# Second layer norm: statistics, centring and the split of its work between ScalarE, VectorE and GpSimd

A Trainium2 kernel in raw Bass, reviewed for correctness before it was run.

## The reference

~~~python
import functools
import jax, jax.numpy as jnp
from jax import lax
import numpy as np
D_MODEL = 2048
BATCH = 1
SEQ = 256
DEPTH = 1
DEC_BATCH = 8
DEC_SEQ = 4
PAST_LEN = 2048
PAGE_SIZE = 128
N_META = 16
ATTN_WIDTH = D_MODEL // 2
N_HEADS = 8
HEAD_DIM = ATTN_WIDTH // N_HEADS
N_KV_HEADS = 4
ROT_DIM = HEAD_DIM // 4
N_IDX_HEADS = 8
IDX_DIM = 64
IDX_ROT_DIM = IDX_DIM // 4
TOPK_MAX = 256
POOL_WIDTH = D_MODEL - ATTN_WIDTH
POOL_WINDOWS = (2, 4, 8, 16)
POOL_GROUP = POOL_WIDTH // len(POOL_WINDOWS)
POOL_CTX = max(POOL_WINDOWS) - 1
MIX_WIDTH = ATTN_WIDTH + POOL_WIDTH
D_FF = 5632
CONV_WIDTH = 3
ROPE_THETA = 500000.0
Q_BLOCK = 128
LN_EPS = 1e-5
DEEPNORM_ALPHA = (2.0 * DEPTH) ** 0.25
DEEPNORM_BETA = (8.0 * DEPTH) ** -0.25
IN_SIZES = (N_HEADS * HEAD_DIM, N_KV_HEADS * HEAD_DIM, N_KV_HEADS * HEAD_DIM,
            N_IDX_HEADS * IDX_DIM, IDX_DIM, N_IDX_HEADS, POOL_WIDTH)
IN_WIDTH = sum(IN_SIZES)
IN_OFFSETS = tuple(int(o) for o in np.cumsum(IN_SIZES)[:-1])
kernel_name = "hymba_dsa_pool_convffn_deepnorm_step"
def layer_norm(x, g, b):
    xf = x.astype(jnp.float32)
    mu = jnp.mean(xf, axis=-1, keepdims=True)
    var = jnp.mean(jnp.square(xf - mu), axis=-1, keepdims=True)
    y = (xf - mu) * lax.rsqrt(var + LN_EPS) * g.astype(jnp.float32) + b.astype(jnp.float32)
    return y.astype(x.dtype)
def rope_partial(x, pos, rot_dim):
    half = rot_dim // 2
    inv_freq = ROPE_THETA ** (-jnp.arange(half, dtype=jnp.float32) / half)
    ang = pos.astype(jnp.float32)[:, None] * inv_freq[None, :]
    cos = jnp.cos(ang)[:, None, :]
    sin = jnp.sin(ang)[:, None, :]
    xr = x[..., :rot_dim].astype(jnp.float32)
    x1, x2 = xr[..., :half], xr[..., half:]
    rot = jnp.concatenate([x1 * cos - x2 * sin, x2 * cos + x1 * sin], axis=-1).astype(x.dtype)
    return jnp.concatenate([rot, x[..., rot_dim:]], axis=-1)
def split_proj(x, w_in):
    h = jnp.einsum('btd,de->bte', x, w_in)
    B, T, _ = h.shape
    q, k, v, iq, ik, iw, p = jnp.split(h, IN_OFFSETS, axis=-1)
    return (q.reshape(B, T, N_HEADS, HEAD_DIM), k.reshape(B, T, N_KV_HEADS, HEAD_DIM),
            v.reshape(B, T, N_KV_HEADS, HEAD_DIM), iq.reshape(B, T, N_IDX_HEADS, IDX_DIM),
            ik, iw, p)
def index_scores(iq, iw, ik):
    s = jnp.einsum('bqhd,bsd->bqhs', iq, ik).astype(jnp.float32) * (IDX_DIM ** -0.5)
    w = iw.astype(jnp.float32) * (N_IDX_HEADS ** -0.5)
    return jnp.einsum('bqhs,bqh->bqs', jax.nn.relu(s), w)
def gather_rows(rows, idx):
    return jax.vmap(lambda r, i: r[i])(rows, idx)
def sparse_attend(q, k_sel, v_sel, valid):
    B, Q, H, Dh = q.shape
    kvh = k_sel.shape[3]
    qg = q.reshape(B, Q, kvh, H // kvh, Dh)
    s = jnp.einsum('bqgrd,bqkgd->bqgrk', qg, k_sel).astype(jnp.float32) * (Dh ** -0.5)
    s = jnp.where(valid[:, :, None, None, :], s, -jnp.inf)
    p = jax.nn.softmax(s, axis=-1).astype(v_sel.dtype)
    o = jnp.einsum('bqgrk,bqkgd->bqgrd', p, v_sel)
    return o.reshape(B, Q, H * Dh)
def prompt_attention(q, k, v, iq, ik, iw, topk):
    B, T = q.shape[:2]
    nb = -(-T // Q_BLOCK)
    pad = nb * Q_BLOCK - T
    key_pos = jnp.arange(T)
    def to_blocks(a):
        a = jnp.pad(a, [(0, 0), (0, pad)] + [(0, 0)] * (a.ndim - 2))
        return a.reshape((B, nb, Q_BLOCK) + a.shape[2:]).swapaxes(0, 1)
    def one_block(args):
        qb, iqb, iwb, pb = args
        score = index_scores(iqb, iwb, ik)
        score = jnp.where(key_pos[None, None, :] <= pb[None, :, None], score, -jnp.inf)
        _, idx = lax.top_k(score, topk)
        valid = idx <= pb[None, :, None]
        return sparse_attend(qb, gather_rows(k, idx), gather_rows(v, idx), valid)
    blocks_pos = jnp.arange(nb * Q_BLOCK).reshape(nb, Q_BLOCK)
    out = lax.map(one_block, (to_blocks(q), to_blocks(iq), to_blocks(iw), blocks_pos))
    return out.swapaxes(0, 1).reshape(B, nb * Q_BLOCK, -1)[:, :T]
def sample_attention(q, k, v, iq, ik, iw, pos, cache_k, cache_v, cache_idx_k, page_table, topk):
    DB, Q = q.shape[:2]
    past_ik = cache_idx_k[page_table].reshape(DB, PAST_LEN, IDX_DIM)
    ik_all = jnp.concatenate([past_ik, ik.astype(past_ik.dtype)], axis=1)
    key_pos = jnp.arange(PAST_LEN + Q)
    score = index_scores(iq, iw, ik_all)
    score = jnp.where(key_pos[None, None, :] <= pos[None, :, None], score, -jnp.inf)
    _, idx = lax.top_k(score, topk)
    valid = idx <= pos[None, :, None]
    in_past = idx < PAST_LEN
    ip = jnp.minimum(idx, PAST_LEN - 1)
    phys = jax.vmap(lambda pt, pg: pt[pg])(page_table, ip // PAGE_SIZE)
    off = ip % PAGE_SIZE
    inew = jnp.clip(idx - PAST_LEN, 0, Q - 1)
    sel = in_past[..., None, None]
    k_sel = jnp.where(sel, cache_k[phys, off], gather_rows(k, inew).astype(cache_k.dtype))
    v_sel = jnp.where(sel, cache_v[phys, off], gather_rows(v, inew).astype(cache_v.dtype))
    return sparse_attend(q.astype(k_sel.dtype), k_sel, v_sel, valid)
def multiscale_pool(p_ext, pos):
    Q = pos.shape[0]
    n_ctx = p_ext.shape[1] - Q
    B, _, C = p_ext.shape
    cs = jnp.concatenate([jnp.zeros((B, 1, C), jnp.float32),
                          jnp.cumsum(p_ext.astype(jnp.float32), axis=1)], axis=1)
    hi = cs[:, n_ctx + 1:]
    x_self = p_ext[:, n_ctx:].astype(jnp.float32)
    outs = []
    for g, w in enumerate(POOL_WINDOWS):
        c0, c1 = g * POOL_GROUP, (g + 1) * POOL_GROUP
        lo = cs[:, n_ctx + 1 - w: n_ctx + 1 - w + Q, c0:c1]
        cnt = jnp.minimum(w, pos + 1).astype(jnp.float32)[None, :, None]
        outs.append((hi[:, :, c0:c1] - lo) / cnt - x_self[:, :, c0:c1])
    return jnp.concatenate(outs, axis=-1).astype(p_ext.dtype)
def conv_ffn(x, u_prefix, w_up, conv_w, conv_b, w_down):
    u = jnp.einsum('btd,de->bte', x, w_up)
    u_ext = jnp.concatenate([u_prefix.astype(u.dtype), u], axis=1)
    Q = u.shape[1]
    c = conv_b
    for j in range(CONV_WIDTH):
        c = c + conv_w[j] * u_ext[:, j:j + Q]
    gate, val = jnp.split(c, 2, axis=-1)
    h = jax.nn.silu(gate) * val
    return jnp.einsum('btf,fd->btd', h, w_down), u_ext[:, -(CONV_WIDTH - 1):]
def trunk_layer(x, pos, pool_prefix, conv_prefix, attend, w_in, w_pool, pool_scale, w_out,
                ln1_g, ln1_b, w_up, conv_w, conv_b, w_down, ln2_g, ln2_b):
    q, k, v, iq, ik, iw, p = split_proj(x, w_in)
    q = rope_partial(q, pos, ROT_DIM)
    k = rope_partial(k, pos, ROT_DIM)
    iq = rope_partial(iq, pos, IDX_ROT_DIM)
    ik = rope_partial(ik[:, :, None, :], pos, IDX_ROT_DIM)[:, :, 0]
    a = attend(q, k, v, iq, ik, iw).astype(x.dtype)
    p_ext = jnp.concatenate([pool_prefix.astype(p.dtype), p], axis=1)
    pooled = multiscale_pool(p_ext, pos)
    B, Q, _ = pooled.shape
    m = jnp.einsum('bqgc,gce->bqge', pooled.reshape(B, Q, len(POOL_WINDOWS), POOL_GROUP),
                   w_pool).reshape(B, Q, POOL_WIDTH) * pool_scale
    mix = jnp.einsum('bqm,md->bqd', jnp.concatenate([a, m], axis=-1), w_out)
    x = layer_norm(DEEPNORM_ALPHA * x + mix, ln1_g, ln1_b)
    f, conv_state = conv_ffn(x, conv_prefix, w_up, conv_w, conv_b, w_down)
    x = layer_norm(DEEPNORM_ALPHA * x + f, ln2_g, ln2_b)
    return x, k, v, ik, p_ext[:, -POOL_CTX:], conv_state
def setup_inputs(seed: int = 0) -> dict:
    key = jax.random.key(seed)
    ks = jax.random.split(key, 24)
    n_pages = PAST_LEN // PAGE_SIZE
    n_used = DEC_BATCH * n_pages
    n_phys = n_used + max(1, n_used // 4)
    nrm = jax.random.normal
    f32 = jnp.float32
    page_table = jax.random.permutation(ks[0], n_phys)[:n_used].reshape(DEC_BATCH, n_pages).astype(jnp.int32)
    return {
        "x_prompt": nrm(ks[1], (BATCH, SEQ, D_MODEL), f32),
        "x_sample": nrm(ks[2], (DEC_BATCH, DEC_SEQ, D_MODEL), f32),
        "cache_k": nrm(ks[3], (DEPTH, n_phys, PAGE_SIZE, N_KV_HEADS, HEAD_DIM), f32),
        "cache_v": nrm(ks[4], (DEPTH, n_phys, PAGE_SIZE, N_KV_HEADS, HEAD_DIM), f32),
        "cache_idx_k": nrm(ks[5], (DEPTH, n_phys, PAGE_SIZE, IDX_DIM), f32),
        "state_pool": nrm(ks[6], (DEPTH, DEC_BATCH, POOL_CTX, POOL_WIDTH), f32),
        "state_conv": nrm(ks[7], (DEPTH, DEC_BATCH, CONV_WIDTH - 1, 2 * D_FF), f32),
        "page_table": page_table,
        "meta_tokens": nrm(ks[8], (N_META, D_MODEL), f32),
        "w_in": nrm(ks[9], (DEPTH, D_MODEL, IN_WIDTH), f32) * D_MODEL ** -0.5,
        "w_pool": nrm(ks[10], (DEPTH, len(POOL_WINDOWS), POOL_GROUP, POOL_GROUP), f32) * POOL_GROUP ** -0.5,
        "pool_scale": 1.0 + 0.02 * nrm(ks[11], (DEPTH, POOL_WIDTH), f32),
        "w_out": nrm(ks[12], (DEPTH, MIX_WIDTH, D_MODEL), f32) * (MIX_WIDTH ** -0.5) * DEEPNORM_BETA,
        "ln1_g": 1.0 + 0.02 * nrm(ks[13], (DEPTH, D_MODEL), f32),
        "ln1_b": 0.01 * nrm(ks[14], (DEPTH, D_MODEL), f32),
        "w_up": nrm(ks[15], (DEPTH, D_MODEL, 2 * D_FF), f32) * D_MODEL ** -0.5,
        "conv_w": nrm(ks[16], (DEPTH, CONV_WIDTH, 2 * D_FF), f32) * CONV_WIDTH ** -0.5,
        "conv_b": 0.01 * nrm(ks[17], (DEPTH, 2 * D_FF), f32),
        "w_down": nrm(ks[18], (DEPTH, D_FF, D_MODEL), f32) * (D_FF ** -0.5) * DEEPNORM_BETA,
        "ln2_g": 1.0 + 0.02 * nrm(ks[19], (DEPTH, D_MODEL), f32),
        "ln2_b": 0.01 * nrm(ks[20], (DEPTH, D_MODEL), f32),
    }
def reference(x_prompt, x_sample, cache_k, cache_v, cache_idx_k, state_pool, state_conv, page_table,
              meta_tokens, w_in, w_pool, pool_scale, w_out, ln1_g, ln1_b, w_up, conv_w, conv_b,
              w_down, ln2_g, ln2_b):
    B, S, D = x_prompt.shape
    DB, QS, _ = x_sample.shape
    T = N_META + S
    xp = jnp.concatenate([jnp.broadcast_to(meta_tokens.astype(x_prompt.dtype)[None], (B, N_META, D)),
                          x_prompt], axis=1)
    xs = x_sample
    pos_p = jnp.arange(T)
    pos_s = PAST_LEN + jnp.arange(QS)
    topk_p = min(TOPK_MAX, S // 4)
    topk_s = min(TOPK_MAX, (PAST_LEN + QS) // 4)
    kp_l, vp_l, ikp_l, poolp_l, convp_l = [], [], [], [], []
    ks_l, vs_l, iks_l, pools_l, convs_l = [], [], [], [], []
    for l in range(DEPTH):
        lw = (w_in[l], w_pool[l], pool_scale[l], w_out[l], ln1_g[l], ln1_b[l],
              w_up[l], conv_w[l], conv_b[l], w_down[l], ln2_g[l], ln2_b[l])
        attend_p = functools.partial(prompt_attention, topk=topk_p)
        attend_s = functools.partial(sample_attention, pos=pos_s, cache_k=cache_k[l], cache_v=cache_v[l],
                                     cache_idx_k=cache_idx_k[l], page_table=page_table, topk=topk_s)
        xp, kp, vp, ikp, poolp, convp = trunk_layer(
            xp, pos_p, jnp.zeros((B, POOL_CTX, POOL_WIDTH), xp.dtype),
            jnp.zeros((B, CONV_WIDTH - 1, 2 * D_FF), xp.dtype), attend_p, *lw)
        xs, ks_, vs_, iks, pools, convs = trunk_layer(
            xs, pos_s, state_pool[l], state_conv[l], attend_s, *lw)
        kp_l.append(kp); vp_l.append(vp); ikp_l.append(ikp); poolp_l.append(poolp); convp_l.append(convp)
        ks_l.append(ks_); vs_l.append(vs_); iks_l.append(iks); pools_l.append(pools); convs_l.append(convs)
    y_prompt = xp[:, N_META:]
    return (y_prompt, xs,
            jnp.stack(kp_l), jnp.stack(vp_l), jnp.stack(ikp_l), jnp.stack(poolp_l), jnp.stack(convp_l),
            jnp.stack(ks_l), jnp.stack(vs_l), jnp.stack(iks_l), jnp.stack(pools_l), jnp.stack(convs_l))
_drawn_inputs = setup_inputs
def setup_inputs(seed=0):
    import zlib
    import numpy as np
    out = dict(_drawn_inputs(seed))
    spreads = {}
    factors = {'pool_scale': 23.284,
     'ln1_b': 5.338,
     'conv_b': 8.0,
     'ln2_g': 8.421,
     'ln2_b': 16.681,
     'cache_k': 5.223,
     'cache_v': 4.117,
     'cache_idx_k': 4.386}
    for name, (base, spread) in spreads.items():
        noise = np.random.default_rng([zlib.crc32(name.encode()), seed]).standard_normal(out[name].shape)
        drawn = base * np.exp(spread * noise) if base else spread * noise
        out[name] = __import__('jax').numpy.asarray(drawn.astype(out[name].dtype))
    for name, factor in factors.items():
        out[name] = (out[name] * factor).astype(out[name].dtype)
    return out
~~~

## The kernel before

This version passed the check below.

Parts that the change does not touch are left out, as marked.

~~~python
import numpy as np
import concourse.bass as bass
from concourse import mybir
from contextlib import ExitStack
D = 2048
META, SEQ, DB, DQ = 16, 256, 8, 4
TP = META + SEQ
TS = DB * DQ
T = TP + TS
NH, KVH, HD = 8, 4, 128
IH, ID = 8, 64
PAST, PAGE = 2048, 128
NPG = PAST // PAGE
NPAGES = DB * NPG
NPHYS = NPAGES + NPAGES // 4
TOPK_P = min(256, SEQ // 4)
TOPK_S = min(256, (PAST + DQ) // 4)
PW, WINS = 1024, (2, 4, 8, 16)
CTX = 15
DFF = 5632
THETA = 500000.0
EPS = 1e-5
ALPHA = 2.0 ** 0.25
SCALE = HD ** -0.5
NEG = float(np.finfo(np.float32).min)
FAR = 1.0e30
KB = D // 128
FB = DFF // 128
CK, CW = 2, 512
RING = 3
IKW = ID + IH
IQ0, IK0, Q0 = 0, 8, 10
KS, PS, VS = 26, 34, 50
MO, AO = 58, 74
NOUT = 4
UP0, NUP = 90, DFF // 256
DN0, NDN = UP0 + 8 * NUP, 4
DNC = FB // CK
END = DN0 + DNC * NDN
SL_IQ, SL_Q, SL_K, SL_P, SL_V, SL_M, SL_A, SL_UP = 0, 1, 3, 4, 6, 7, 11, 15
SL_DN = SL_UP + NUP
M0 = META - 2
NQ = T - M0
NY = T - META
PT = TP - M0
NW = NQ + 2
KR, VR, VP = 16, 16, 6
NSTEP, UNIT = 8, 4
SEG = 544
NSEG = 4 * SEG
P_EXT = CTX + TP + DB * (CTX + DQ)
PS0 = CTX + TP
P_OUT = PS0 - CTX
U_EXT = PT + DB * (2 + DQ) + 4
UO = PT + DB * (2 + DQ) - 2
PQ = ((14, 104, 66, 0), (64, 104, 168, 66), (168, 104, 272, 234))
KC = (0, 102, 200, 272)
NEW = T - KC[2]
TURNED = ((0, 66, 0, 50, 0), (66, 102, 0, 104, 50), (168, 66, 38, 66, 154),
          (234, 102, 0, 104, 220), (336, 98, 0, 104, 324), (434, 72, 32, 72, 428))
TURN = ((58, (0, 1)), (59, (2, 3)), (60, (4, 5)), (61, (6, 7)), (62, ()))
FILL = {0: (63, (8,)), 1: (None, (9,)), 2: (64, (10,)), 3: (None, (11,)), 4: (None, (12,)), 5: (None, (13,)),
        6: (65, (14,)), 7: (None, (15,)), 8: (66, (16,)), 9: (None, (17,)), 10: (None, (18,)), 11: (67, (19,)),
        12: (68, (20,)), 13: (None, (21,)), 14: (69, (22,)), 15: (None, (23,)), 16: (None, (24,)), 17: (None, (25,)),
        18: (70, (26,)), 19: (None, (27,)), 20: (71, (28,)), 21: (None, (29, 30)), 22: (None, (31,)), 23: (None, ())}
CENTRE = (range(1, KB), tuple(k for k in range(3, KB) if k != 7))
AFFINE = (4, 10, 14)
GATHERED = 11
FIRST_GATHERED = (8, 4)
YS = 3
X1_AT = {5: (0,), 6: (1,), 7: (2, 3), 8: (4,), 9: (5,), 14: (6,), 15: (7,), 16: (8, 9), 17: (10,),
         22: (11,), 23: (12,), 24: (13, 14), 25: (15,)}
HFIRST = 34
def h_block(k):
    return (k + HFIRST) % FB
def slot_of(n):
    return n % RING
def loads(n):
    return n // RING + 1
def key_page(j):
    step, b, i = j // 16, j // UNIT % 4, j % UNIT
    return NPG * (4 * (step // 4) + b) + 4 * (step % 4) + i
def units_after(i):
    twice = (9, 12, 15, 18, 21, 25)
    if i < 3 or i == 7 or i > 29:
        return range(0)
    first = i - 3 - (i > 7) + sum(d < i for d in twice)
    return range(first, first + 1 + (i in twice))
def layer(nc, xT, w_iq, w_ik, w_in, w_out, w_up, w_down, kT_cache, v_cache, ik_cache, pages,
          pool_ctx, conv_ctx, w_pool, pool_scale, ln1, ln2, conv_p,
          ident_c, e8_c, sel_c, new_c, rope_c, count_c,
          yT, kT_out, vT_out, ikT_out, pT_out, cT_out):
    f32, f32r, i32 = mybir.dt.float32, mybir.dt.float32r, mybir.dt.int32
    ALU, ACT, AX = mybir.AluOpType, mybir.ActivationFunctionType, mybir.AxisListType
    at = [-(-nc.sbuf_base // 32) * 32]
    def region(size):
# ... lines 97 to 108 left out
    v_ring_x = put("v_ring_x", [128, VR - VP, 512], f32, xr + 2 * NPG * 512 + 1024)
    ln_b = put("ln_b", [128, 9, NY], f32, xr)
    sq = put("sq", [128, KB, NQ], f32, xr + KB * T * 4)
    raw = put("raw", [128, RING, CK * CW])
    w_hi = put("w_hi", [128, RING, CK * CW], f32r)
    w_lo = put("w_lo", [128, RING, CK * CW], f32r)
    ident = put("ident", [128, 128])
    ones = put("ones", [128, 128])
    ln1_sb = put("ln1_sb", [128, 2, KB])
    ln2_sb = put("ln2_sb", [128, 2, KB])
    psc = put("psc", [128, 8])
    tiny = put("tiny", [128, 16])
    top8 = put("top8", [128, 8])
    sel_k = put("sel_k", [128, 8])
# ... lines 123 to 126 left out
    sel_sb = put("sel_sb", [128, 2, TS])
    ln_s = put("ln_s", [128, 12])
    wsel = put("wsel", [128, 2, TS])
    e8_at = region(512)
# ... lines 131 to 203 left out
    at[0] = second
    h_hi = put("h_hi", [128, FB, NY], f32r)
    h_lo = put("h_lo", [128, FB, NY], f32r)
    c_state = put("c_state", [128, 2 * FB, 18])
    f2 = at[0]
# ... lines 209 to 213 left out
    assert at[0] <= nc.sbuf_usable_end, at[0]
    z2 = put("z2", [128, KB, NY], f32, f2)
    assert f2 + KB * NY * 4 <= nc.sbuf_usable_end
    with ExitStack() as ctx:
        G = ctx.enter_context(nc.psum_tensor("G", [128, 4, 512], f32))
        A = ctx.enter_context(nc.psum_tensor("A", [128, 4, 512], f32))
        def sem(name):
            return ctx.enter_context(nc.semaphore(name))
# ... lines 222 to 256 left out
        shift_mm, shift_kept, shifted, prepared = sem("shift_mm"), sem("shift_kept"), sem("shifted"), sem("prepared")
        squared, part_mm, part_a, part_b, total_mm = sem("squared"), sem("part_mm"), sem("part_a"), sem("part_b"), sem("total_mm")
        z_gathered, sq_gathered = sem("z_gathered"), sem("sq_gathered")
        y_high, y_low = sem("y_high"), sem("y_low")
        u_ready, u_kept, gb_kept = sem("u_ready"), sem("u_kept"), sem("gb_kept")
        mean_kept, var_done, sd_done, rstd_kept, rstd_mm = (
            sem("mean_kept"), sem("var_done"), sem("sd_done"), sem("rstd_kept"), sem("rstd_mm"))
        centred, scaled, normed, normed_dve, x1_hi, x1_lo = (
            sem("centred"), sem("scaled"), sem("normed"), sem("normed_dve"), sem("x1_hi"), sem("x1_lo"))
# ... lines 266 to 343 left out
        def _(sp):
# ... lines 345 to 352 left out
            SPE = mybir.EngineType.SP
# ... lines 354 to 448 left out
            for k, n in [(k, 2) for k in range(0, KB - 2, 2)] + [(KB - 2, 1), (KB - 1, 1)]:
                by_dve = sum(b < k + n for b in AFFINE)
                sp.wait_ge(normed, k + n - by_dve)
                if by_dve:
                    sp.wait_ge(normed_dve, by_dve)
                sp.dma_start(yT[:, k:k + n, META:T], z2[:, k:k + n, :]).then_inc(rows_out, 16)
            sp.wait_ge(rows_out, 16 * (4 + KB // 2))
        @block.tensor
        def _(pe):
# ... lines 458 to 687 left out
            def prompt_scores(n):
                if n % 2 == 0 and n:
                    pe.wait_ge(pa_lo, n)
                for t0, rows, keys, col in PQ:
                    mm = pe.matmul(A[0:rows, 0, col:col + keys], q_t[:, n, t0:t0 + rows], k_t[:, n // 2, 0:keys],
                                   start=True, stop=True)
                mm.then_inc(pa_s, 1)
# ... lines 695 to 720 left out
            def value_turn(a):
                if a:
                    pe.wait_ge(v_kept, a)
                t0, t1 = (*KC[0:3], T)[a:a + 2]
                for h in range(KVH):
                    mm = pe.transpose(A[0:t1 - t0, 3, 128 * h:128 * h + 128], v_t[:, h, t0:t1], ident[:])
                mm.then_inc(v_turned, 1)
            def probs_turn(k):
# ... lines 729 to 829 left out
            def shift_sum(z, last_slab, round_):
                pe.wait_ge(g_free, 4 * last_slab + 1)
                pe.matmul(A[:, 0, 0:z.shape[2]], ones[:], z[:, 0, :], start=True, stop=True).then_inc(shift_mm, 1)
            def first_sums():
                pe.wait_ge(g_free, 4 * SL_UP)
                for acc, src, ready, squares_done, bank in ((1, z1q, z_gathered, 0, 1), (2, sq, sq_gathered, KB, 2)):
# ... lines 836 to 839 left out
                    for k in range(first, 16):
                        q = 32 * (k % 4)
                        mm = pe.matmul(A[q:q + 32, bank, 0:NQ], ones[:, 0:32], ln_a[:, acc] if k == first else src[:, k, :],
                                       start=k < first + 4, stop=k >= 12)
                    mm.then_inc(part_mm, 1)
            def first_spread():
                for bank, part, kept in ((3, 3, part_a), (0, 4, part_b)):
                    pe.wait_ge(kept, 1)
                    pe.matmul(A[:, bank, 0:NQ], ones[:], ln_a[:, part, :], start=True, stop=True).then_inc(total_mm, 1)
            def sums(z, tmp, slab, round_):
                n = z.shape[2]
                pe.wait_ge(z_gathered, 1 + GATHERED)
                pe.wait_ge(sq_gathered, 1 + GATHERED)
                pe.matmul(A[0:32, 1, 0:n], ones[:, 0:32], tmp[:, 1, :], start=True, stop=False)
                pe.matmul(A[32:64, 2, 0:n], ones[:, 0:32], tmp[:, 2, :], start=True, stop=False)
                for q in range(4):
                    pe.wait_ge(g_free, 4 * (slab + 3) + q + 1)
                    mm = pe.matmul(A[32 * q:32 * q + 32, 1, 0:n], ones[:, 0:32], z[:, 12 + q, :], start=q != 0, stop=True)
                mm.then_inc(part_mm, 1)
                for q in range(4):
                    pe.wait_ge(squared, KB * round_ + 12 + q + 1)
                    mm = pe.matmul(A[32 * q:32 * q + 32, 2, 0:n], ones[:, 0:32], tmp[:, 5 + q, :], start=q != 1, stop=True)
                mm.then_inc(part_mm, 1)
            def warm(count):
                for _ in range(count):
                    pe.matmul(G[:, 0, 0:128], ones[:], ones[:], start=True, stop=True)
            def totals(tmp, n, round_):
                pe.wait_ge(part_a, round_ + 1)
                pe.matmul(A[:, 3, 0:n], ones[:], tmp[:, 3, :], start=True, stop=True).then_inc(total_mm, 1)
                for a in range(2):
                    pe.wait_ge((part_a, part_b)[a], round_ + 1)
                    for i, t0 in enumerate((0, 128, n - 128)):
                        mm = pe.matmul(A[:, 0, 4 * a + i:4 * a + i + 1], tmp[:, 3 + a, t0:t0 + 128], ones[:, 0:1],
                                       start=True, stop=True)
                mm.then_inc(total_mm, 1)
                warm(2)
                pe.wait_ge(rstd_kept, 2)
                for i, t0 in enumerate((0, 128, 256)):
                    m = min(128, n - t0)
                    mm = pe.matmul(A[:, 1, t0:t0 + m], ln_s[:, 6 + i:7 + i].to_broadcast([128, 128]), ident[:, 128 - m:128],
                                   start=True, stop=True)
                mm.then_inc(rstd_mm, 1)
            z1q = z1[:, :, M0:T]
            for s in range(NOUT):
                for c in range(4):
                    chunk(AO + 4 * s + c, SL_A + s, CK * c, 0, 7, mix_parts, NQ)
                    if s == 1 and c == 0:
                        shift_sum(z1q, SL_A, 0)
            def y_parts(k):
                return y_hi[:, k], y_lo[:, k]
            for i in range(YS):
                for c in range(8):
                    if i == 0:
                        pe.wait_ge(y_low, CK * c + CK + 1)
                    chunk(UP0 + 8 * i + c, SL_UP + i, CK * c, 0, KB - 1, y_parts, NW)
                    if i == 0 and c == 0:
                        first_sums()
                    if i == 0 and c == 1:
                        first_spread()
            for i in range(YS, NUP):
                for c in range(8):
                    if i == YS:
                        pe.wait_ge(x1_lo, CK * c + CK)
                    chunk(UP0 + 8 * i + c, SL_UP + i, CK * c, 0, KB - 1, x_late, NQ)
            for s in range(NDN):
                for c in range(DNC):
                    if s == 0 and c == 0:
                        pe.wait_ge(h_split, 2 * NUP - 2)
                    if s == 0 and c == (2 * NUP - 2) // CK:
                        pe.wait_ge(h_split, 2 * NUP)
                    chunk(DN0 + DNC * s + c, SL_DN + s, CK * c, 0, FB - 1, h_parts, NY)
                    if s == 1 and c == 2:
                        shift_sum(z2, SL_DN, 1)
            sums(z2, ln_b, SL_DN, 1)
            totals(ln_b, NY, 1)
        @block.gpsimd
        def _(pool):
            PL = mybir.EngineType.Pool
            pool.memset(ones[:], 1.0).then_inc(preset, 1)
            pool.memset(tiny[:], EPS).then_inc(preset, 1)
            pool.memset(sc[:], NEG).then_inc(preset, 1)
            pool.memset(cand[:], 2.0).then_inc(preset, 1)
# ... lines 922 to 935 left out
            pool.wait_ge(p_acc, IH)
            for i, (t0, n, keys, col) in enumerate(PQ):
                view = p_score[0:n, col:col + keys]
                pool.affine_select(out=view, in_=view, pattern=[[-1, keys]], compare_op=ALU.is_ge,
                                   fill=NEG if i else -FAR, base=t0, channel_multiplier=1).then_inc(p_causal, 1)
            pool.wait_ge(late_in, 96)
            pool.wait_ge(p_raw, IH)
# ... lines 943 to 946 left out
            for u in range(1, 32, 2):
                load_value_unit(pool, PL, u)
            def centre(z, tmp, blocks, round_):
                pool.wait_ge(mean_kept, round_ + 1)
                for k in blocks:
                    pool.tensor_tensor(z[:, k], z[:, k], tmp[:, 0], ALU.subtract).then_inc(centred, 1)
            def gather(z, tmp):
                for k in range(1, 12):
                    if k < 4:
# ... lines 956 to 958 left out
                    if k > 1:
                        pool.wait_ge(z_gathered, k)
                    pool.tensor_tensor(tmp[:, 1], z[:, 0] if k == 1 else tmp[:, 1], z[:, k], ALU.add).then_inc(z_gathered, 1)
                    pool.wait_ge(squared, KB + k + 1)
                    if k > 1:
                        pool.wait_ge(sq_gathered, k)
                    pool.tensor_tensor(tmp[:, 2], tmp[:, 5] if k == 1 else tmp[:, 2], tmp[:, 5 + k % 4],
                                       ALU.add).then_inc(sq_gathered, 1)
            def conv_context(i):
# ... lines 968 to 976 left out
            pool.wait_ge(y_low, KB + 1)
            centre(z1[:, :, M0:T], ln_a, CENTRE[0], 0)
            for i in range(NUP):
                if i:
# ... lines 981 to 994 left out
            for k in range(KB):
                pool.tensor_tensor(z2[:, k], x_hi[:, k, META:T].bitcast(f32), x_lo[:, k, META:T].bitcast(f32),
                                   ALU.add).then_inc(residual, 1)
            gather(z2, ln_b)
            centre(z2, ln_b, CENTRE[1], 1)
        @block.scalar
        def _(act):
# ... lines 1002 to 1063 left out
            act.activation(wtok[0:104].rearrange("p a h -> p (a h)"), A[0:104, 1, 0:16], ACT.Copy,
                           scale=w_scale).then_inc(wtok_kept, 1)
            act.wait_ge(iq_roped, 4)
            for half in range(2):
# ... lines 1068 to 1111 left out
            def keep_exp(g):
                act.wait_ge(s_top, g + 1)
                act.activation(s_all[:, g, :], s_all[:, g, :], ACT.Exp, bias=stat[:, 12 + g:13 + g], scale=SCALE,
                               accum_out=stat[:, 14 + g:15 + g]).then_inc(s_exp, 1)
            def keep_map(g):
                if g == 0:
                    act.wait_ge(k_used, 30)
                for m in (2 * g, 2 * g + 1):
                    act.wait_ge(pool_mm, m + 1)
                    act.activation(m_hi[:, m, M0:T], A[:, 2 + m % 2, 0:NQ], ACT.Copy, scale=psc[:, m:m + 1]).then_inc(m_high, 1)
            for i in range(32):
                hi(KS + 2 + i)
# ... lines 1124 to 1184 left out
            def keep_mix(g):
                act.wait_ge(o_read, 5 * (g + 1))
                act.wait_ge(s_rsum, 1)
                act.activation(o_mix[:, g, :], A[:, 3, 128 * g:128 * g + 128], ACT.Copy,
                               scale=stat[:, 16 + g:17 + g]).then_inc(mix_kept, 1)
            for i, (f, units) in enumerate(TURN):
                if i < 4:
# ... lines 1192 to 1197 left out
                if i == 3:
                    act.wait_ge(pn_t, 1)
                    act.wait_ge(preset, 9)
                    act.activation(p_new[0:NEW].rearrange("p g t -> p (g t)"), A[0:NEW, 0, 0:256], ACT.Copy,
                                   scale=is_new[0:NEW, 0:1]).then_inc(pn_kept, 1)
                if i == 4:
                    keep_new(1)
# ... lines 1205 to 1216 left out
            for n in range(NH):
                act.wait_ge(pa_m, n + 1)
                for i, (t0, rows, keys, col) in enumerate(PQ):
                    act.activation(prob[0:rows, col:col + keys], prob[0:rows, col:col + keys], ACT.Exp,
                                   bias=tiny[0:rows, 3 + i:4 + i], scale=SCALE,
                                   accum_out=tiny[0:rows, 6 + i:7 + i]).then_inc(pa_e, 1)
                p, h = n // 2, n % 2
                fill(6 * p + 2 * h)
# ... lines 1225 to 1241 left out
                           A[:, 2, 0:256].rearrange("p (g m c) -> p g m c", g=2, m=NH), ACT.Copy).then_inc(sa_hi, 1)
            hi(75)
            def keep_shift(tmp, round_):
                act.wait_ge(shift_mm, round_ + 1)
                if round_:
                    act.wait_ge(residual, KB)
                act.activation(tmp[:, 0], A[:, 0, 0:tmp.shape[2]], ACT.Copy, scale=1.0 / 128).then_inc(shift_kept, 1)
            def first_squares(g):
                for k in range(4 * g, 4 * g + 4):
                    if g == 0:
                        act.wait_ge(shifted, k + 1)
                    else:
                        act.wait_ge(g_free, 4 * SL_A + k + 1)
                    act.activation(sq[:, k], z1q[:, k], ACT.Square).then_inc(squared, 1)
            def scaled_high(g):
                for k in range(4 * g, 4 * g + 4):
                    act.activation(y_hi[:, k, 0:NQ], z1q[:, k], ACT.Copy, scale=ln1_sb[:, 0, k:k + 1]).then_inc(y_high, 1)
            def x1_high(k):
                act.wait_ge(scaled, k + 1)
                act.activation(x_hi[:, k, M0:T], z1q[:, k], ACT.Identity, bias=ln1_sb[:, 1, k:k + 1]).then_inc(x1_hi, 1)
            def squares(g):
                if g:
                    act.wait_ge(sq_gathered, 4 * g)
                for q in range(4):
                    if g == 0:
                        act.wait_ge(shifted, 4 + q + 1)
                    else:
                        act.wait_ge(g_free, 4 * (SL_DN + g) + q + 1)
                    act.activation(ln_b[:, 5 + q], z2[:, 4 * g + q], ACT.Square).then_inc(squared, 1)
            def second_norm():
                act.wait_ge(part_mm, 3)
                act.activation(ln_b[:, 3], A[:, 1, 0:NY], ACT.Copy).then_inc(part_a, 1)
                act.wait_ge(total_mm, 3)
                act.activation(ln_b[:, 0], A[:, 3, 0:NY], ACT.Copy, scale=1.0 / (32 * D)).then_inc(mean_kept, 1)
                act.wait_ge(var_done, 2)
                act.activation(ln_s[:, 3:6], ln_s[:, 0:3], ACT.Sqrt, bias=tiny[:, 15:16]).then_inc(sd_done, 1)
                for k in range(KB):
                    if k in AFFINE:
                        continue
                    act.wait_ge(scaled, KB + k + 1)
                    act.activation(z2[:, k], z2[:, k], ACT.Identity, scale=ln2_sb[:, 0, k:k + 1],
                                   bias=ln2_sb[:, 1, k:k + 1]).then_inc(normed, 1)
            z1q = z1[:, :, M0:T]
            for f in range(AO, UP0):
                hi(f + 2)
                if f == AO + 4:
                    keep_shift(ln_a, 0)
                if f in (AO + 7, AO + 9, AO + 13):
                    first_squares((f - AO - 5) // 4)
                if f == AO + 3:
                    act.activation(y_hi[:, :, NQ:NW].rearrange("p k c -> p c k"), ln1_sb[:], ACT.Copy).then_inc(y_high, 1)
                if f in (AO + 8, AO + 10, AO + 14):
                    scaled_high((f - AO - 6) // 4)
                if f == AO + 13:
                    act.activation(tiny[:, 14:15], tiny[:, 15:16], ACT.Sqrt)
            first_squares(3)
            scaled_high(3)
            hi(UP0 + 2)
            hi(UP0 + 3)
            act.wait_ge(part_mm, 1)
            act.activation(ln_a[:, 3], A[:, 1, 0:NQ], ACT.Copy).then_inc(part_a, 1)
            hi(UP0 + 4)
            act.wait_ge(total_mm, 1)
            act.activation(ln_a[:, 0], A[:, 3, 0:NQ], ACT.Copy, scale=1.0 / (32 * D)).then_inc(mean_kept, 1)
            act.wait_ge(var_done, 1)
            act.activation(ln_a[:, 2], ln_a[:, 1], ACT.Sqrt, bias=tiny[:, 15:16]).then_inc(sd_done, 1)
            for c in range(5, 10):
                for k in X1_AT[c]:
# ... lines 1310 to 1315 left out
            def keep_up(i):
                for j in range(4):
# ... lines 1318 to 1324 left out
                    if i < YS:
                        act.activation(u_ext[:, j, 0:PT], conv[:, j, 0:PT], ACT.Identity, scale=-1.0,
                                       bias=w_gb[:, j, 1:2]).then_inc(act_own, 1)
                        act.activation(samples(u_ext[:, j, PT:PT + 6 * DB], 2 + DQ, 2, DQ),
                                       conv[:, j, PT:NQ].rearrange("p (b q) -> p b q", q=DQ), ACT.Identity, scale=-1.0,
                                       bias=w_gb[:, j, 1:2]).then_inc(u_kept, 1)
                    else:
                        act.activation(u_ext[:, j, 0:PT], G[:, j, 0:PT], ACT.Copy).then_inc(act_own, 1)
                        act.activation(samples(u_ext[:, j, PT:PT + 6 * DB], 2 + DQ, 2, DQ),
                                       G[:, j, PT:NQ].rearrange("p (b q) -> p b q", q=DQ), ACT.Copy).then_inc(g_free, 1)
            def first_tap(i, j):
# ... lines 1336 to 1344 left out
                act.activation(conv[:, j, 0:UO], u_ext[:, j, 0:UO], ACT.Identity,
                               scale=cp_sb[:, t, 0:1], bias=cp_sb[:, t, 3:4]).then_inc(conv_a, 1)
            def gate_silu(i):
                act.wait_ge(conv_v, i * 4 + 2)
                act.activation(conv[:, 0:2, 0:UO], conv[:, 0:2, 0:UO], ACT.Silu).then_inc(silu_done, 1)
            def gate_high(i):
                act.wait_ge(gated_done, i + 1)
                p = h_block(2 * i)
                act.activation(h_hi[:, p:p + 2, 0:SEQ], gated[:, :, 0:SEQ], ACT.Copy).then_inc(h_high, 1)
                act.activation(h_hi[:, p:p + 2, SEQ:NY].rearrange("p j (b q) -> p j b q", q=DQ),
                               gated[:, :, PT:PT + 6 * DB].rearrange("p j (b q) -> p j b q", q=6)[:, :, :, 0:DQ],
                               ACT.Copy).then_inc(h_high, 1)
# ... lines 1357 to 1382 left out
            for n in range(DN0 + 6, END):
                hi(n)
                c = n - DN0 - DNC
                if c == 6:
                    keep_shift(ln_b, 1)
                if c == 14:
                    squares(0)
                if c == DNC + 6:
                    squares(1)
                if c == 2 * DNC + 6:
                    squares(2)
                    act.activation(tiny[:, 14:15], tiny[:, 15:16], ACT.Sqrt)
            squares(3)
            second_norm()
        @block.vector
        def _(dve):
# ... lines 1399 to 1727 left out
            def prompt_soft(n):
                dve.wait_ge(pa_s, n + 1)
                if n:
                    dve.wait_ge(pa_t, n)
                for i, (t0, rows, keys, col) in enumerate(PQ):
                    then(dve.tensor_tensor_reduce(prob[0:rows, col:col + keys], A[0:rows, 0, col:col + keys],
                                                  p_score[0:rows, col:col + keys], 1.0, NEG, ALU.add, ALU.max,
                                                  tiny[0:rows, i:i + 1]))
                dve.tensor_scalar(tiny[0:104, 3:6], tiny[0:104, 0:3], -SCALE, None, ALU.mult).then_inc(pa_m, 1)
                dve.wait_ge(pa_e, 3 * n + 3)
                then(dve.reciprocal(tiny[0:104, 9:12], tiny[0:104, 6:9]))
                for i, (t0, rows, keys, col) in enumerate(PQ):
                    ins = dve.tensor_scalar(prob[0:rows, col:col + keys], prob[0:rows, col:col + keys],
                                            tiny[0:rows, 9 + i:10 + i], None, ALU.mult)
                ins.then_inc(pa_n, 1)
            def fill(i):
                f, _ = FILL[i]
                if f is not None:
                    lo(f + 2)
                    if f % 4 == 1:
                        keep_m(SL_M + (f - MO) // 4, f)
            for p in range(NH // 2):
                for h in range(2):
                    prompt_soft(2 * p + h)
                    fill(6 * p + 2 * h)
                    fill(6 * p + 2 * h + 1)
                for e, (c0, c1) in enumerate(((0, 154), (154, PT))):
                    dve.wait_ge(pa_hi, 2 * p + e + 1)
                    dve.tensor_tensor(a_lo[:, 2 * p:2 * p + 2, M0 + c0:M0 + c1],
                                      A[:, e, 0:2 * (c1 - c0)].rearrange("p (h c) -> p h c", h=2),
                                      a_hi[:, 2 * p:2 * p + 2, M0 + c0:M0 + c1].bitcast(f32),
                                      ALU.subtract).then_inc(pa_lo, 1)
                fill(6 * p + 4)
                fill(6 * p + 5)
            lo(74)
            dve.wait_ge(sa_hi, 1)
            dve.tensor_tensor(a_lo[:, :, TP:T].rearrange("p m (g c) -> p g m c", g=2),
                              A[:, 2, 0:256].rearrange("p (g m c) -> p g m c", g=2, m=NH),
                              a_hi[:, :, TP:T].rearrange("p m (g c) -> p g m c", g=2).bitcast(f32),
                              ALU.subtract).then_inc(sa_lo, 1)
            keep_m(SL_M + 3, 73)
            lo(75)
            z1q = z1[:, :, M0:T]
            def unshift(z, tmp, round_):
                dve.wait_ge(shift_kept, round_ + 1)
                for k in range(4):
                    dve.tensor_tensor(z[:, k], z[:, k], tmp[:, 0], ALU.subtract).then_inc(shifted, 1)
            def second_norm():
                dve.wait_ge(part_mm, 4)
                dve.tensor_copy(ln_b[:, 4], A[:, 2, 0:NY]).then_inc(part_b, 1)
                dve.wait_ge(mean_kept, 2)
                then(dve.tensor_tensor(z2[:, 0], z2[:, 0], ln_b[:, 0], ALU.subtract))
                dve.wait_ge(total_mm, 4)
                then(dve.tensor_scalar(ln_s[:, 0:3], A[:, 0, 0:3], 1.0 / (32 * D), None, ALU.mult))
                then(dve.tensor_tensor(ln_s[:, 0:3], ln_s[:, 0:3], ln_s[:, 0:3], ALU.mult))
                dve.scalar_tensor_tensor(out=ln_s[:, 0:3], in0=A[:, 0, 4:7], scalar=1.0 / (32 * D), in1=ln_s[:, 0:3],
                                         op0=ALU.mult, op1=ALU.subtract).then_inc(var_done, 1)
                then(dve.tensor_tensor(z2[:, 1], z2[:, 1], ln_b[:, 0], ALU.subtract))
                dve.wait_ge(sd_done, 2)
                dve.reciprocal(ln_s[:, 6:9], ln_s[:, 3:6]).then_inc(rstd_kept, 1)
                then(dve.tensor_tensor(z2[:, 2], z2[:, 2], ln_b[:, 0], ALU.subtract))
                dve.wait_ge(rstd_mm, 1)
                for k in range(KB):
                    if k in CENTRE[1]:
                        dve.wait_ge(centred, len(CENTRE[0]) + CENTRE[1].index(k) + 1)
                    elif k > 2:
                        then(dve.tensor_tensor(z2[:, k], z2[:, k], ln_b[:, 0], ALU.subtract))
                    dve.tensor_tensor(z2[:, k], z2[:, k], A[:, 1, 0:NY], ALU.mult).then_inc(scaled, 1)
                    if k - 1 in AFFINE:
                        dve.wait_ge(scaled, KB + k)
                        dve.tensor_scalar(z2[:, k - 1], z2[:, k - 1], ln2_sb[:, 0, k - 1:k], ln2_sb[:, 1, k - 1:k],
                                          ALU.mult, ALU.add).then_inc(normed_dve, 1)
            def scaled_low(k):
                dve.wait_ge(y_high, k + 2)
                dve.scalar_tensor_tensor(out=y_lo[:, k, 0:NQ], in0=z1q[:, k], scalar=ln1_sb[:, 0, k:k + 1],
                                         in1=y_hi[:, k, 0:NQ].bitcast(f32), op0=ALU.mult,
                                         op1=ALU.subtract).then_inc(y_low, 1)
            def x1_scale(k):
                if k:
                    dve.wait_ge(centred, k)
                dve.scalar_tensor_tensor(out=z1q[:, k], in0=z1q[:, k], scalar=ln1_sb[:, 0, k:k + 1], in1=A[:, 1, 0:NQ],
                                         op0=ALU.mult, op1=ALU.mult).then_inc(scaled, 1)
            def x1_rest(k):
                dve.wait_ge(x1_hi, k + 1)
                dve.scalar_tensor_tensor(out=x_lo[:, k, M0:T], in0=z1q[:, k], scalar=ln1_sb[:, 1, k:k + 1],
                                         in1=x_hi[:, k, M0:T].bitcast(f32), op0=ALU.add,
                                         op1=ALU.subtract).then_inc(x1_lo, 1)
            def unshift_partial(k):
                dve.wait_ge(shift_kept, 1)
                dve.wait_ge(g_free, 4 * SL_A)
                dve.tensor_tensor(z1q[:, k], z1q[:, k], ln_a[:, 0], ALU.subtract).then_inc(prepared, 1)
            def add_up(src, acc, blocks, done):
                for k in blocks:
                    ins = dve.tensor_tensor(ln_a[:, acc], src[:, 0] if k == 1 else ln_a[:, acc], src[:, k], ALU.add)
                    if k == FIRST_GATHERED[acc - 1]:
                        ins.then_inc(done, 1)
                    else:
# ... lines 1825 to 1874 left out
            for k in range(12, 16):
                scaled_low(k)
            dve.wait_ge(part_mm, 2)
            dve.tensor_copy(ln_a[:, 4], A[:, 2, 0:NQ]).then_inc(part_b, 1)
            lo(UP0 + 4)
            dve.wait_ge(mean_kept, 1)
            then(dve.tensor_tensor(ln_a[:, 1], ln_a[:, 0], ln_a[:, 0], ALU.mult))
            dve.wait_ge(total_mm, 2)
            dve.scalar_tensor_tensor(out=ln_a[:, 1], in0=A[:, 0, 0:NQ], scalar=1.0 / (32 * D), in1=ln_a[:, 1],
                                     op0=ALU.mult, op1=ALU.subtract).then_inc(var_done, 1)
            then(dve.tensor_tensor(z1q[:, 0], z1q[:, 0], ln_a[:, 0], ALU.subtract))
            dve.wait_ge(sd_done, 1)
            dve.reciprocal(A[:, 1, 0:NQ], ln_a[:, 2]).then_inc(rstd_kept, 1)
            dve.wait_ge(rstd_kept, 1)
# ... lines 1889 to 1926 left out
            def gate_low(i):
# ... lines 1928 to 1932 left out
                dve.tensor_tensor(hl[:, :, 0:SEQ], gated[:, :, 0:SEQ], hh[:, :, 0:SEQ],
                                  ALU.subtract).then_inc(h_split, 1)
                dve.tensor_tensor(hl[:, :, SEQ:NY].rearrange("p j (b q) -> p j b q", q=DQ),
                                  gated[:, :, PT:PT + 6 * DB].rearrange("p j (b q) -> p j b q", q=6)[:, :, :, 0:DQ],
                                  hh[:, :, SEQ:NY].rearrange("p j (b q) -> p j b q", q=DQ),
                                  ALU.subtract).then_inc(h_split, 1)
            for i in range(NUP):
# ... lines 1940 to 1958 left out
            def residual_shift(k):
                dve.wait_ge(shift_kept, 2)
                dve.wait_ge(residual, k + 1)
                dve.scalar_tensor_tensor(out=z2[:, k], in0=z2[:, k], scalar=ALPHA, in1=ln_b[:, 0],
                                         op0=ALU.mult, op1=ALU.subtract).then_inc(prepared, 1)
            done = DN0 + 6
            for s in range(NDN):
                end = DN0 + DNC * (s + 1)
                for n in range(done, min(end + 2, END)):
                    lo(n)
                    c = n - DN0 - DNC
                    if c == 7:
                        unshift(z2, ln_b, 1)
                    if c in (9, 11, 13):
                        for k in range(4 + 2 * (c - 9), 8 + 2 * (c - 9)):
                            residual_shift(k)
                done = end + 2
                for j in range(4):
                    k = 4 * s + j
                    wait_tile(dve, SL_DN + s, j, end - 1)
                    if s == 0:
                        dve.wait_ge(residual, k + 1)
                        dve.scalar_tensor_tensor(out=z2[:, k], in0=z2[:, k], scalar=ALPHA, in1=G[:, j, 0:NY],
                                                 op0=ALU.mult, op1=ALU.add).then_inc(g_free, 1)
                    else:
                        dve.wait_ge(prepared, 12 + k - 3)
                        dve.tensor_tensor(z2[:, k], G[:, j, 0:NY], z2[:, k], ALU.add).then_inc(g_free, 1)
            dve.wait_ge(g_free, 4 * (SL_DN + NDN))
            second_norm()
def constants():
# ... lines 1989 to 1999 left out
    pos = np.concatenate([np.arange(TP), PAST + np.tile(np.arange(DQ), DB)]).astype(f)
# ... lines 2001 to 2012 left out
def kernel(x_prompt, x_sample, cache_k, cache_v, cache_idx_k, state_pool, state_conv, page_table,
# ... lines 2014 to 2053 left out
    args = [nc.dram_tensor(f"in_{n}", v.shape, mybir.dt.from_np(v.dtype), kind="ExternalInput").ap()
            for n, v in ins.items()]
    args += [nc.dram_tensor(f"out_{n}", s, mybir.dt.float32, kind="ExternalOutput").ap() for n, s in outs.items()]
# ... lines 2057 to 2071 left out
~~~

## The change

The tail of the kernel is one dependent chain, and this version shortens the second layer norm in it. VectorE now keeps the partial sums and ScalarE the partial squares. VectorE centres blocks 0 to 3 straight from the totals in PSUM, without waiting for the SBUF copy of the mean, while GpSimd centres blocks 4 to 15. The per-token sum and sum of squares get separate PSUM banks and separate `total_mm` steps, so the variance starts earlier, and the factor 1/(32·D) moves into the Sqrt activation's scale.

~~~diff
--- before.py
+++ after.py
@@ -62,9 +62,9 @@
 FILL = {0: (63, (8,)), 1: (None, (9,)), 2: (64, (10,)), 3: (None, (11,)), 4: (None, (12,)), 5: (None, (13,)),
         6: (65, (14,)), 7: (None, (15,)), 8: (66, (16,)), 9: (None, (17,)), 10: (None, (18,)), 11: (67, (19,)),
         12: (68, (20,)), 13: (None, (21,)), 14: (69, (22,)), 15: (None, (23,)), 16: (None, (24,)), 17: (None, (25,)),
         18: (70, (26,)), 19: (None, (27,)), 20: (71, (28,)), 21: (None, (29, 30)), 22: (None, (31,)), 23: (None, ())}
-CENTRE = (range(1, KB), tuple(k for k in range(3, KB) if k != 7))
+CENTRE = (range(1, KB), range(4, KB))
 AFFINE = (4, 10, 14)
 GATHERED = 11
 FIRST_GATHERED = (8, 4)
 YS = 3
@@ -868,11 +868,11 @@
                 pe.matmul(A[:, 3, 0:n], ones[:], tmp[:, 3, :], start=True, stop=True).then_inc(total_mm, 1)
                 for a in range(2):
                     pe.wait_ge((part_a, part_b)[a], round_ + 1)
                     for i, t0 in enumerate((0, 128, n - 128)):
-                        mm = pe.matmul(A[:, 0, 4 * a + i:4 * a + i + 1], tmp[:, 3 + a, t0:t0 + 128], ones[:, 0:1],
+                        mm = pe.matmul((A[:, 0, i:i + 1], G[:, 1, i:i + 1])[a], tmp[:, 3 + a, t0:t0 + 128], ones[:, 0:1],
                                        start=True, stop=True)
-                mm.then_inc(total_mm, 1)
+                    mm.then_inc(total_mm, 1)
                 warm(2)
                 pe.wait_ge(rstd_kept, 2)
                 for i, t0 in enumerate((0, 128, 256)):
                     m = min(128, n - t0)
@@ -1268,14 +1268,14 @@
                     else:
                         act.wait_ge(g_free, 4 * (SL_DN + g) + q + 1)
                     act.activation(ln_b[:, 5 + q], z2[:, 4 * g + q], ACT.Square).then_inc(squared, 1)
             def second_norm():
-                act.wait_ge(part_mm, 3)
-                act.activation(ln_b[:, 3], A[:, 1, 0:NY], ACT.Copy).then_inc(part_a, 1)
+                act.wait_ge(part_mm, 4)
+                act.activation(ln_b[:, 4], A[:, 2, 0:NY], ACT.Copy).then_inc(part_b, 1)
                 act.wait_ge(total_mm, 3)
                 act.activation(ln_b[:, 0], A[:, 3, 0:NY], ACT.Copy, scale=1.0 / (32 * D)).then_inc(mean_kept, 1)
                 act.wait_ge(var_done, 2)
-                act.activation(ln_s[:, 3:6], ln_s[:, 0:3], ACT.Sqrt, bias=tiny[:, 15:16]).then_inc(sd_done, 1)
+                act.activation(ln_s[:, 3:6], ln_s[:, 0:3], ACT.Sqrt, bias=tiny[:, 15:16], scale=1.0 / (32 * D)).then_inc(sd_done, 1)
                 for k in range(KB):
                     if k in AFFINE:
                         continue
                     act.wait_ge(scaled, KB + k + 1)
@@ -1772,27 +1772,29 @@
                 dve.wait_ge(shift_kept, round_ + 1)
                 for k in range(4):
                     dve.tensor_tensor(z[:, k], z[:, k], tmp[:, 0], ALU.subtract).then_inc(shifted, 1)
             def second_norm():
-                dve.wait_ge(part_mm, 4)
-                dve.tensor_copy(ln_b[:, 4], A[:, 2, 0:NY]).then_inc(part_b, 1)
-                dve.wait_ge(mean_kept, 2)
-                then(dve.tensor_tensor(z2[:, 0], z2[:, 0], ln_b[:, 0], ALU.subtract))
+                def centre(k):
+                    then(dve.scalar_tensor_tensor(out=z2[:, k], in0=A[:, 3, 0:NY], scalar=-1.0 / (32 * D), in1=z2[:, k],
+                                                  op0=ALU.mult, op1=ALU.add))
+                dve.wait_ge(part_mm, 3)
+                dve.tensor_copy(ln_b[:, 3], A[:, 1, 0:NY]).then_inc(part_a, 1)
+                dve.wait_ge(total_mm, 3)
+                centre(0)
                 dve.wait_ge(total_mm, 4)
                 then(dve.tensor_scalar(ln_s[:, 0:3], A[:, 0, 0:3], 1.0 / (32 * D), None, ALU.mult))
-                then(dve.tensor_tensor(ln_s[:, 0:3], ln_s[:, 0:3], ln_s[:, 0:3], ALU.mult))
-                dve.scalar_tensor_tensor(out=ln_s[:, 0:3], in0=A[:, 0, 4:7], scalar=1.0 / (32 * D), in1=ln_s[:, 0:3],
-                                         op0=ALU.mult, op1=ALU.subtract).then_inc(var_done, 1)
-                then(dve.tensor_tensor(z2[:, 1], z2[:, 1], ln_b[:, 0], ALU.subtract))
+                then(dve.tensor_tensor(ln_s[:, 0:3], A[:, 0, 0:3], ln_s[:, 0:3], ALU.mult))
+                dve.wait_ge(total_mm, 5)
+                dve.tensor_tensor(ln_s[:, 0:3], G[:, 1, 0:3], ln_s[:, 0:3], ALU.subtract).then_inc(var_done, 1)
+                centre(1)
                 dve.wait_ge(sd_done, 2)
                 dve.reciprocal(ln_s[:, 6:9], ln_s[:, 3:6]).then_inc(rstd_kept, 1)
-                then(dve.tensor_tensor(z2[:, 2], z2[:, 2], ln_b[:, 0], ALU.subtract))
+                centre(2)
+                centre(3)
                 dve.wait_ge(rstd_mm, 1)
                 for k in range(KB):
                     if k in CENTRE[1]:
                         dve.wait_ge(centred, len(CENTRE[0]) + CENTRE[1].index(k) + 1)
-                    elif k > 2:
-                        then(dve.tensor_tensor(z2[:, k], z2[:, k], ln_b[:, 0], ALU.subtract))
                     dve.tensor_tensor(z2[:, k], z2[:, k], A[:, 1, 0:NY], ALU.mult).then_inc(scaled, 1)
                     if k - 1 in AFFINE:
                         dve.wait_ge(scaled, KB + k)
                         dve.tensor_scalar(z2[:, k - 1], z2[:, k - 1], ln2_sb[:, 0, k - 1:k], ln2_sb[:, 1, k - 1:k],
~~~

## The check

The check is the build for the chip, then a run in the instruction-level simulator with its race detector on. The run must end, and the outputs must be finite and agree with the reference within bounds. The ways it can end:

A. it passes
B. a data race: two accesses to the same memory (SBUF, PSUM or DRAM) that nothing orders, a PSUM bank conflict among them
C. a semaphore race: a wait that different increments can meet, or an increment or clear that is not ordered with a wait and can change what the wait sees
D. deadlock or hang: instructions wait on each other for ever, whether the build finds the cycle, the simulator stops, or the run times out
E. NaN or inf turns up in an output or on the way
F. wrong values: finite, but they differ from the reference by more than the check allows
G. a read of memory that was never written or still holds another tile's data, or an access out of bounds
H. the build refuses the kernel: no space, an operand or instruction that the hardware rules do not allow, or a check of the builder such as low-precision accumulation
I. the chip stops the program with an error

## The review, before the run

**Bank 3 of A (least trust).** PE writes it once with `pe.matmul(A[:, 3, 0:n], ones[:], tmp[:, 3, :], ...).then_inc(total_mm, 1)`, which brings `total_mm` to 3. Two engines now leave on that same value.
- ScalarE runs `act.wait_ge(total_mm, 3)` and then reads `A[:, 3, 0:NY]` into `ln_b[:, 0]`.
- VectorE runs `dve.wait_ge(total_mm, 3)` and then `centre(0)`, whose `in0=A[:, 3, 0:NY]` is the same bank on all 128 partitions.

Nothing orders the two reads. The old code had VectorE wait on `mean_kept` and read the SBUF copy, and that wait is gone. VectorE finished its `part_a` copy before PE could issue the total, and ScalarE's `part_b` copy is short. Both reads are therefore likely to start together and stream 288 columns each.

The Trainium skill, "PSUM — Partial Sum Buffer", counts two engines on one bank and quadrant as a collision, with a ScalarE read against a VectorE read included. `centre(1)` has no order with the ScalarE read either; only `sd_done` orders `centre(2)` and `centre(3)`. No byte is written, so a detector that needs one write would stay silent. One that works by bank would not. In the lines shown, the earlier version gives no case of ScalarE and VectorE reading one bank unordered.

**Bank 0 of A and bank 1 of G.** The sums go to `A[:, 0, 0:3]` (`total_mm` 4) and the squares to `G[:, 1, 0:3]` (`total_mm` 5). VectorE reads bank 0 of A after 4, while PE may be writing bank 1 of G, so those banks differ. G bank 1 was evacuated earlier: `sums` waits `g_free` up to `4 * (slab + 3) + 4`, which covers the last slab. `warm(2)` writes G bank 0 only. Safe.

**Banks 1 and 2 of A.** VectorE reads bank 1 after `part_mm` 3 while PE writes bank 2. ScalarE reads bank 2 after `part_mm` 4. PE rewrites bank 1 only after `rstd_kept` 2, which VectorE gives after its read. Safe.

**Semaphore counts.** `total_mm` gets two increments in `first_spread`, then 3, 4 and 5; the waits are 3, 4 and 5. `part_a` is incremented by ScalarE in round 0 and VectorE in round 1, and `part_b` the other way round. Each second increment follows `part_mm` 3 or 4, which PE gives after its wait for the first. No wait can be met by the wrong increment.

**Centred blocks.** `CENTRE[1]` is `range(4, KB)`, 12 blocks. The wait `len(CENTRE[0]) + CENTRE[1].index(k) + 1` runs from 16 to 27, and 15 + 12 = 27. `index` and `in` work on a range. Blocks 0 to 3 each have one `centre` call, and block 7 is now GpSimd's.

**z2 overwrites.** Before `total_mm` 3, PE has waited `z_gathered` 12, `sq_gathered` 12 and all 32 `squared`. The gather and square reads of blocks 0 to 3 have ended before VectorE writes them.

**ln_b.** Rows 3 and 4 swap writers, each still behind `part_mm`; PE reads after `part_a` or `part_b`. VectorE no longer reads row 0 in this norm. Safe.

**Deadlock.** `part_a` needs `part_mm` 3, `part_b` needs `part_mm` 4, `var_done` needs `total_mm` 5, and `sd_done` and `rstd_kept` follow. There is no cycle.

**Numerics.** With A0 = 32·Σz and G1 = 32·Σz², `ln_s` becomes G1 − A0²/(32D) = 32D·var. Sqrt with `scale=1.0 / (32 * D)` and the EPS bias gives sqrt(var + eps). 32·D is 2^16, so the scale is exact. The sign in `centre` is right.

**Operands.** Each VectorE instruction takes one PSUM tensor at most. Every PSUM column read was written.

A 0.42, B 0.51, C 0.02, D 0.01, E 0.01, F 0.01, G 0.01, H 0.01, I 0.00

Forecast: B

## The result

The version failed with a data race.

~~~text
PsumBankConflict: PSUM bank conflict (core 0): Activation READ(A) and the earlier DVE READ(A) both use PSUM bank 7, partitions 0-31, and nothing orders them: the earlier instruction is DVE instruction #1209 and engine Activation is only synchronized with DVE instructions through #1208. Two engines may not access one 2048-byte PSUM bank within the same 32-partition quadrant at the same time, reads included and whether or not their bytes overlap (here partitions 0-127 on DVE and 0-127 on Activation): the bank is one single-ported RAM per partition and the hardware does not arbitrate. On trn2 the NEFF runs to completion and NRT reports TRAINIUM_NC_ERROR_TYPE_PSUM_COLLISION (NRT_EXEC_COMPLETED_WITH_ERR, code 1004), a colliding read can return corrupted data and a colliding Activation or DVE write is mostly dropped; measured for every pairing of a PE write, an Activation read or write and a DVE read or write in one block, clean across quadrants and across banks. Order the two with a semaphore wait, or put them on different banks. (neuron-cc's scheduler fences such pairs, in a pass concourse does not run; Tile serializes the accesses to each PSUM bank.)
Prior Instruction I-21945 : DVE TensorScalarPtr wait:S[total_mm]>=3 out=[dt.float32@z2_143_set:[[4608, 128], [1, 288]]] in=[dt.float32@A_set+1536:[[2048, 128], [1, 288]], -0.0000152587890625, dt.float32@z2_143_set:[[4608, 128], [1, 288]]] op0=AluOpType.mult reverse0=False op1=AluOpType.add reverse1=False apply_transpose=False is_tensor_scalar_addr=False is_scalar_tensor_tensor=True is_tensor_tensor_scan=False negate_second_output=False  update:S[dve_own]++1
Current Instruction I-19361 : ACT Activation wait:S[total_mm]>=3 out=[dt.float32@ln_b_54_set:[[2592, 128], [1, 288]]] in=[dt.float32@A_set+1536:[[2048, 128], [1, 288]], 0, 0.0000152587890625, 0] func=ActivationFunctionType.Copy  update:S[mean_kept]++1
Prior Instruction Traceback:
  File
~~~

## The repair

A later version passed the same check. Against the failing version:

~~~diff
--- before.py
+++ after.py
@@ -1772,19 +1772,19 @@
                 dve.wait_ge(shift_kept, round_ + 1)
                 for k in range(4):
                     dve.tensor_tensor(z[:, k], z[:, k], tmp[:, 0], ALU.subtract).then_inc(shifted, 1)
             def second_norm():
                 def centre(k):
                     then(dve.scalar_tensor_tensor(out=z2[:, k], in0=A[:, 3, 0:NY], scalar=-1.0 / (32 * D), in1=z2[:, k],
                                                   op0=ALU.mult, op1=ALU.add))
                 dve.wait_ge(part_mm, 3)
                 dve.tensor_copy(ln_b[:, 3], A[:, 1, 0:NY]).then_inc(part_a, 1)
-                dve.wait_ge(total_mm, 3)
+                dve.wait_ge(mean_kept, 2)
                 centre(0)
                 dve.wait_ge(total_mm, 4)
                 then(dve.tensor_scalar(ln_s[:, 0:3], A[:, 0, 0:3], 1.0 / (32 * D), None, ALU.mult))
                 then(dve.tensor_tensor(ln_s[:, 0:3], A[:, 0, 0:3], ln_s[:, 0:3], ALU.mult))
                 dve.wait_ge(total_mm, 5)
                 dve.tensor_tensor(ln_s[:, 0:3], G[:, 1, 0:3], ln_s[:, 0:3], ALU.subtract).then_inc(var_done, 1)
                 centre(1)
                 dve.wait_ge(sd_done, 2)
                 dve.reciprocal(ln_s[:, 6:9], ln_s[:, 3:6]).then_inc(rstd_kept, 1)
~~~

## Why

The fault is two reads of one PSUM bank released by the same semaphore value. PE writes the column totals with `pe.matmul(A[:, 3, 0:n], ones[:], tmp[:, 3, :], start=True, stop=True).then_inc(total_mm, 1)`. `first_spread` gave `total_mm` two increments in the first norm, so this one brings it to 3.

ScalarE then runs `act.wait_ge(total_mm, 3)` and copies `A[:, 3, 0:NY]` into `ln_b[:, 0]`. VectorE runs `dve.wait_ge(total_mm, 3)` and `centre(0)`, whose `in0=A[:, 3, 0:NY]` is the same bank. Both reads are ordered behind PE's write. Neither is ordered against the other.

The message matches these two instructions.
- The address `A_set+1536` is 3·512 fp32 columns into a row of A, so the bank index is 3. G has four banks and A has four, so the tool's bank 7 is A's last bank.
- The VectorE instruction writes z2 at offset 0, which is block 0. Its scalar is -0.0000152587890625, which is -1/(32·2048). It is therefore `centre(0)`.
- The ScalarE instruction writes `ln_b` and updates `mean_kept`, so it is the mean copy.

The tool says that ScalarE is synchronized with VectorE through #1208, while `centre(0)` is #1209. This fits the code. The instruction before `centre(0)` is the `tensor_copy` that increments `part_a`. PE waits for `part_a` before it issues the total, and ScalarE waits for the total. That chain covers the `tensor_copy` and nothing after it. That #1208 is this copy is read from the code order; the message does not name it.

Before the change there was no such pair. VectorE ran `dve.wait_ge(mean_kept, 2)` and subtracted `ln_b[:, 0]`, the copy in SBUF. The change moved the operand to PSUM and dropped the wait that had also kept VectorE behind ScalarE's read.

The same gap was open for `centre(1)`. `total_mm` 5 needs `part_b`, which ScalarE gives before its mean copy, so that value says nothing about the copy. Only `sd_done` 2, which ScalarE gives after the copy, orders `centre(2)` and `centre(3)`. The report names only the pair with `centre(0)`.

The repair changes one line: `dve.wait_ge(total_mm, 3)` becomes `dve.wait_ge(mean_kept, 2)`. ScalarE gives `mean_kept` its second increment when the mean copy completes. `centre(0)` and every later VectorE read of bank 3 then follow ScalarE's only read of it in this norm. Because ScalarE itself waited for `total_mm` 3, the new wait also keeps VectorE behind PE's write.

This is a cure: a real order is added, and the later version passed the same check. The price is that `centre(0)` again starts only after ScalarE's copy, so it no longer starts on the total itself.

Nothing else in the change had to move. The G bank for the squares, the split of `total_mm` into 4 and 5, the swapped writers of `part_a` and `part_b`, the Sqrt scale and `CENTRE[1]` are all in the version that passed.

The evidence does not show how long the two reads would overlap, nor what the repair costs in time.

## On a chip

Yes, if the two reads overlap in time: the PSUM page of the Trainium skill measures a ScalarE read against a VectorE read of one bank and quadrant as a collision, where the run ends with status 1004 and the readers mostly get wrong data. Here that could spoil both z2 block 0 and the mean in `ln_b[:, 0]` that GpSimd subtracts from blocks 4 to 15. No chip run is shown, so the overlap itself rests only on both reads being released by the same value.

## The review in hindsight

The review was right, and it named the pair that the tool reported. The deciding step was to list every engine that leaves on `total_mm` 3 and see that both read `A[:, 3, 0:NY]`, with the former `mean_kept` wait gone. It also saw that `centre(1)` was still open and that `sd_done` closes `centre(2)` and `centre(3)`.

It left A at 0.42 because "a detector that needs one write would stay silent". The skill page it had just cited counts reads against reads as a collision, and the tool applies the same rule.

One safe line is loose. "VectorE no longer reads row 0 in this norm" holds only for `second_norm`: `unshift(z2, ln_b, 1)` and `residual_shift` read `ln_b[:, 0]` as the shift. These reads come before the `part_a` copy in VectorE's program order, so the conclusion of that line stands.

## What to carry to other kernels

When a change makes an engine read PSUM directly in place of another engine's SBUF copy, look for who else reads that bank. A wait on the copy had two uses: the data was ready, and the copying engine had left the bank. Replacing it with a wait on the producer keeps the first and does not by itself give the second. Two consumers on different engines released by one semaphore value need an order between them when they read one bank and quadrant, even though neither writes.
